# A change to a kernel

A Trainium2 kernel in raw Bass. Each change is traced through the code before it is run; then its result is given, and at the end why.

## The inputs

From the reference program:

~~~python
D_MODEL = 1024
BATCH = 1
SEQ = 256
DEPTH = 2
HEAD_DIM = 64
N_HEADS = D_MODEL // HEAD_DIM
N_KV_HEADS = 4
GROUP = N_HEADS // N_KV_HEADS
ROPE_THETA = 10000.0
RMS_EPS = 1e-6
NEG_INF = -1e30
POS_INF = 1e30
IDX_HEADS = 8
IDX_DIM = HEAD_DIM
DSA_TOPK = 256
DSA_Q_BLOCK = 128
CMP_LEN = 32
CMP_STRIDE = 16
CMP_HIDDEN = 256
SLC_LEN = 64
SLC_TOPN = 16
WINDOW = 512
NSA_Q_BLOCK = 64
N_NSA_BRANCH = 3
D_FF = 256 * ((8 * D_MODEL // 3 + 255) // 256)
N_EXPERTS = 8
TOP_K_EXPERTS = 2
D_FF_EXPERT = 7 * D_MODEL // 2
N_A_LAYERS = max(1, DEPTH // 2)
N_B_LAYERS = DEPTH - N_A_LAYERS
N_DENSE_LAYERS = (DEPTH + 1) // 2
N_MOE_LAYERS = DEPTH // 2
A_WIDTHS = (N_HEADS * HEAD_DIM, N_KV_HEADS * HEAD_DIM, N_KV_HEADS * HEAD_DIM, IDX_HEADS * IDX_DIM, IDX_DIM, IDX_HEADS)
A_IN = sum(A_WIDTHS)
B_IN = N_HEADS * HEAD_DIM + N_NSA_BRANCH * N_HEADS
KV_WIDTH = 2 * N_NSA_BRANCH * N_KV_HEADS * HEAD_DIM
F32 = jnp.float32
DEPTH_2 = 1
GRID_W = 64
CTX_LEN = 256
D_MIX = D_MODEL
def setup_inputs(seed=0):
    out = dict(first_inputs(seed))
    for name, value in second_inputs(seed + 1).items():
        if name != "x":
            out[name + "_2"] = value
    return out
def setup_inputs(seed=0):
    import zlib
    import numpy as np
    out = dict(_drawn_inputs(seed))
    spreads = {}
    factors = {'kv_gain': 3.488,
     'b_kv_ada': 8.0,
     'g_post_ffn_2': 4.748,
     'conv_b_2': 8.0,
     'mlstm_skip_2': 3.585,
     'b_router_group_2': 2.72,
     'b_router_expert_2': 8.0}
    for name, (base, spread) in spreads.items():
        noise = np.random.default_rng([zlib.crc32(name.encode()), seed]).standard_normal(out[name].shape)
        drawn = base * np.exp(spread * noise) if base else spread * noise
        out[name] = jnp.asarray(drawn.astype(out[name].dtype))
    for name, factor in factors.items():
        out[name] = (out[name] * factor).astype(out[name].dtype)
    return out
~~~

## The kernel

This version passes the check below. Parts that the changes do not touch are left out, as marked.

~~~python
import math
from contextlib import ExitStack
import numpy as np
import concourse.bass as bass
from concourse import mybir
F32 = mybir.dt.float32
I32 = mybir.dt.int32
ACT = mybir.ActivationFunctionType
ALU = mybir.AluOpType
AX = mybir.AxisListType.X
P = 128
D = 1024
KT = D // P
T = 256
NT = T // P
HD = 64
NH = 16
NKV = 4
IDX_H = 8
TOPK = 64
NCMP = 15
# ... lines 22 to 33 left out
SCALE = HD ** -0.5
# ... lines 35 to 60 left out
def program(nc, A, out):
    with ExitStack() as ctx:
        def sb(name, shape, dt=F32):
            return ctx.enter_context(nc.sbuf_tensor(name, shape, dt))
        def sem(name):
            return ctx.enter_context(nc.semaphore(name))
# ... lines 67 to 75 left out
        uT = sb("uT", [P, KT, T])
        sq = sb("sq", [P, KT, T])
        xn = sq
        root = sb("root", [P, T])
        rstd = sb("rstd", [P, T])
        trig = sb("trig", [P, 2, T])
        cact = sb("cact", [P, 3 * KT])
        mods = sb("mods", [P, 96 + 16 + 96])
        gsc = sb("gsc", [P, 10 * KT])
        arena = sb("arena", [P, 11296 + NPACK2])
        tmp = sb("tmp", [P, 2, 512])
        cols = sb("cols", [P, 96])
        small = sb("small", [P, 12, 48])
        psum = ctx.enter_context(nc.psum_tensor("psum", [P, 8, 512], F32))
        def pk(name, *dims):
            o, w = OFF[name]
            ap = pack[:, o:o + w]
            if dims:
                ap = ap.rearrange(f"p (a b) -> p a b", a=dims[0])
            return ap
        def ar(o, n):
            return arena[:, o:o + n]
# ... lines 98 to 102 left out
        qT = ar(1024, 2048).rearrange("p (a n) -> p a n", a=8)
# ... lines 104 to 113 left out
        oT = ar(8192, 2048).rearrange("p (a n) -> p a n", a=8)
# ... lines 115 to 137 left out
        uf = ar(10272, 1024).rearrange("p (a n) -> p a n", a=4)
        pack2 = ar(11296, NPACK2)
        act2 = uT.rearrange("p a n -> p (a n)").rearrange("p (a n) -> p a n", a=4)
        v2 = sq.rearrange("p a n -> p (a n)").rearrange("p (a n) -> p a n", a=4)
# ... lines 142 to 152 stand in the diff
        t1r = bdv.rearrange("p (s n) -> p s n", s=2)
        prer, br_ = b3v(tmp[:, 0]), b3v(tmp[:, 1])
        top8 = sb("top8", [P, 8])
        s_pack = sem("pack_in"); s_pos = sem("pos_in"); s_x = sem("x_in")
# ... lines 157 to 159 left out
        s_row = sem("modulation_row"); s_rowc = sem("modulation_row_taken")
        class Mix:
            def __init__(self, tag, E, F, N, nland, tab):
# ... lines 163 to 175 left out
                flat = uT.rearrange("p a n -> p (a n)")
# ... lines 177 to 185 left out
        by_token = sq.rearrange("p a n -> p (a n)").rearrange("p (t n) -> p t n", t=NT)
        res = sem("results")
        act_took = sem("act_took"); dve_took = sem("dve_took")
        vec = sem("vector_steps")
        consts = sem("consts_ready")
        s_cact = sem("c_activated")
        s_hT = sem("h_ready")
        s_ang = sem("angles_ready"); s_trig = sem("trig_ready")
        s_sq = sem("squares_ready"); s_norm = sem("normed"); s_part = sem("blocks_scaled")
# ... lines 195 to 202 stand in the diff
        s_xb = sem("windows_ready")
        s_top = sem("top_found"); s_e = sem("top_exponential"); s_lg = sem("gates_by_token")
        s_a = sem("choices_ready"); s_tab = sem("tables_ready")
        s_fin = sem("final_rows")
# ... lines 207 to 214 left out
        ident = pk("ident")
        stream, state = [], {"slot": 0}
        landed = [0] * NSLOT
        place, freed = {}, {}
        def add(name, src, a, b, rel=None, slot=None):
# ... lines 220 to 285 left out
        took_sem = {"A": act_took, "V": dve_took}
        seen = {"A": 0, "V": 0}
        mark = {}
        def open_job(pe, label, who):
            n = len(jobs)
            if n >= len(RR):
                _, w, k = jobs[n - len(RR)]
                pe.wait_ge(took_sem[w], k)
            taken[who] += 1
            jobs.append((label, who, taken[who]))
            mark.setdefault(label, []).append((took_sem[who], taken[who]))
            return psum[:, RR[n % len(RR)], :], mark[label][-1]
        def next_job(eng, label, who):
            n = [i for i, j in enumerate(jobs) if j[1] == who][seen[who]]
            assert jobs[n][0] == label, (jobs[n], label)
            seen[who] += 1
            eng.wait_ge(res, n + 1)
            return psum[:, RR[n % len(RR)], :]
        def b3(ap, a):
# ... lines 305 to 323 stand in the diff
            return mods[:, KT * i:KT * i + KT]
        def M2(i, which):
            return mods[:, 112:208].rearrange("p (a w) -> p a w", w=2)[:, KT * i:KT * i + KT, which]
        ctx_sq = ar(6160, 2048).rearrange("p (k n) -> p k n", k=KT)
        root_c, rstd_c = trig[:, 0, :], trig[:, 1, :]
# ... lines 329 to 334 left out
        def _(pe):
            def chunk(name):
                slot, val, a, b = place[name]
                pe.wait_ge(land[slot], val)
                return ring[:, slot, 0:a * b].rearrange("p (a b) -> p a b", a=a)
            def column_sums(n, acc, base):
                pe.wait_ge(s_acc, n)
                for j in range(4):
                    mm = pe.matmul(psum[:, 0, base + j:base + j + 1], acc[:, P * j:P * j + P], ones[:, 0:1],
# ... lines 344 to 369 stand in the diff
                norm.n += 1
                pe.wait_ge(s_sq, norm.n)
                for k in range(KT):
                    mm = pe.matmul(b[:, 0:T], ones[:], sq[:, k, :], start=(k == 0), stop=(k == KT - 1))
                mm.then_inc(res, 1)
            norm.n = 0
            def proj(label, who, wt, c0, nblk, X, rows=P, last=False, kt=KT):
                b, took = open_job(pe, label, who)
# ... lines 378 to 402 left out
            def rope_unit(kind, r):
                pe.wait_ge(*mark["raw"][r])
# ... lines 405 to 408 left out
                elif kind in ("dup", "vdup"):
                    for j in range(2):
                        for m in (("dup", "rotdup") if kind == "dup" else ("dup",)):
                            b, _ = open_job(pe, m, "V")
                            for i in range(2):
                                mm = pe.matmul(b[:, T * i:T * i + T], pk(f"{m}{i}"), src[:, j, :], start=True, stop=True)
                            mm.then_inc(res, 1)
                else:
                    for m in ("dup0", "rotdup0"):
# ... lines 418 to 462 stand in the diff
                    pe.wait_ge(s_hid, half + h + 1)
                    if h % 2 == 0:
                        down.w = dchunk()
                    for f in range(2):
                        for j in range(KT):
                            st = h == 0 and f == 0
                            mm = pe.matmul(psum[:, 4 + j // 2, T * (j % 2):T * (j % 2) + T],
                                           down.w[:, 2 * (h % 2) + f, P * j:P * j + P], hid[:, h % 2, f, :],
                                           start=(st and j % 2 == 0),
                                           stop=(h == ntot - 1 and f == 1), skip_group_check=True)
                    mm.then_inc(s_dn, 1)
                for h in range(ntot):
                    if h % 2 == 0:
                        ffn.g = names[h // 2][0]()
                    if half + h >= 2:
                        pe.wait_ge(s_sg, half + h - 1)
# ... lines 479 to 485 left out
                    if half + h >= 2:
                        pe.wait_ge(s_hid, half + h - 1)
# ... lines 488 to 497 left out
            def settle():
                pe.wait_ge(act_took, taken["A"])
                pe.wait_ge(dve_took, taken["V"])
            def zero_sums():
                for i in range(4):
                    pe.matmul(psum[:, 4 + i, :], zeros[:], pk("causal"), start=True, stop=False,
                              skip_group_check=True)
# ... lines 505 to 535 left out
            def gather(M):
                N = M.N
# ... lines 538 to 544 left out
            def first_mixture():
                M = mix[0]
                N, CH = M.N, M.CH
                wg, wu = (slot_view(M.slots[r], KT, 512) for r in range(2))
                wd = slot_view(M.slots[2], 4, D)
                def clear_y():
                    for i in range(2):
                        pe.matmul(psum[:, 2 + i, 0:1], zeros[:], zeros[:, 0:1], start=True, stop=False,
                                  skip_group_check=True)
# ... lines 554 to 611 left out
            def second_mixture():
                M = mix[1]
                N = M.N
# ... lines 615 to 630 left out
                with pe.Fori(0, last + 1) as q:
# ... lines 632 to 634 left out
                    for f in range(4):
                        for k in range(KT):
                            for hc in range(2):
                                o = P * f + HD * hc
                                mm = pe.matmul(psum[HD * hc:HD * hc + HD, 0, N * f:N * f + N], w[:, k, o:o + HD],
                                               M.xg[:, k, :], start=(k == 0), stop=(k == KT - 1),
                                               skip_group_check=True)
                    mm.then_inc(M.g, 1)
                    w = chunk_of(q, 1)
                    for f in range(4):
                        for k in range(KT):
                            for hc in range(2):
                                o = P * f + HD * hc
                                mm = pe.matmul(psum[HD * hc:HD * hc + HD, 1, N * f:N * f + N], w[:, k, o:o + HD],
                                               M.xg[:, k, :], start=(k == 0), stop=(k == KT - 1),
                                               skip_group_check=True)
# ... lines 651 to 659 left out
                    for f in range(4):
                        for half in range(2):
                            mm = pe.matmul(psum[HD * half:HD * half + HD, 2 + half, :], M.hidden[:, 0, N * f:N * f + N],
                                           w[:, f, 512 * half:512 * half + 512], start=(f == 0), stop=(f == 3),
                                           skip_group_check=True)
# ... lines 665 to 674 left out
            c2 = cact[:, KT:3 * KT].rearrange("p (k a) -> p k a", a=2)
# ... lines 676 to 710 left out
            for t in range(NT):
                L = P * (t + 1)
                for h in range(IDX_H):
                    b, _ = open_job(pe, "I", "A")
                    r = (h % 2) * HD
                    pe.matmul(b[:, 0:L], iqT[r:r + HD, h // 2, P * t:P * t + P], ikd[r:r + HD, 0:L],
                              start=True, stop=True).then_inc(res, 1)
# ... lines 718 to 724 stand in the diff
                    proj("mix", "V", w, 256 * i, 2, oT)
                    if i == 1:
                        frees(f"wout.{n}")
                    if 2 * n + i:
# ... lines 729 to 731 left out
            settle()
            pe.wait_ge(s_norm, 2)
            ffn(static_names("ffn", 6), 0, HALVES0, uT)
# ... lines 735 to 770 left out
            pe.wait_ge(*mark["w1"][1])
# ... lines 772 to 792 left out
            w = chunk("wq.2")
            tokproj("gates", "A", w, 0, 48, uT)
            frees("wq.2")
            rope_unit("pair", 15)
            pe.wait_ge(s_rope, 16)
            pe.wait_ge(*mark["vc"][0])
            pe.wait_ge(*mark["v"][2])
            attention("nsa",
                      [lambda r, g, L: kcT[r:r + HD, g, :], lambda r, g, L: kd[r:r + HD, 1, g, 0:L],
# ... lines 802 to 815 stand in the diff
            settle()
            zero_sums()
            first_mixture()
            pe.wait_ge(s_y, 2)
            w = chunk("ctx2")
            for t in range(NT):
                for g in range(2):
                    b, _ = open_job(pe, "xT", "V")
# ... lines 824 to 856 left out
            pe.wait_ge(*mark["uf"][1])
            pe.wait_ge(*mark["cw"][1])
# ... lines 859 to 865 left out
            pe.wait_ge(*mark["ab"][3])
# ... lines 867 to 877 left out
            pe.wait_ge(*mark["xm"][3])
# ... lines 879 to 933 left out
            units = mlstm_units()
            for s in range(len(units) + 3):
# ... lines 936 to 952 left out
                if s >= 3:
# ... lines 954 to 957 left out
                    pe.wait_ge(*mark["sT"][u])
# ... lines 959 to 972 left out
            pe.wait_ge(*mark["fT"][1])
            for n in range(2):
                w = chunk(f"out2.{n}")
                for i in range(2):
                    b, _ = open_job(pe, "y", "A")
                    for jj in range(2):
                        for k in range(KT):
                            X = sq[:, k, :] if k < 4 else uf[:, k - 4, :]
# ... lines 981 to 1002 left out
        def _(act):
            def copy_job(label, dst, view):
                b = next_job(act, label, "A")
                act.activation(dst, view(b), ACT.Copy).then_inc(act_took, 1)
            def norm(X, ready):
# ... lines 1008 to 1011 left out
                act.activation(sq[:], X[:], ACT.Square).then_inc(s_sq, 1)
                b = next_job(act, "ms", "A")
                act.activation(root[:], b[:, 0:T], ACT.Sqrt, bias=epsc[:, 0:1]).then_inc(act_took, 1)
            norm.n = 0
            def shift(dst, s, signal=None):
                for k in range(KT):
                    shift.n += 1
                    act.wait_ge(s_part, shift.n)
                    ins = act.activation(dst[:, k, :], dst[:, k, :], ACT.Identity, bias=s[:, k:k + 1])
                if signal is not None:
                    ins.then_inc(signal, 1)
            shift.n = 0
            def raws(r, rows=P, n=2):
                if r >= 2:
# ... lines 1026 to 1059 stand in the diff
                    if half + h >= 2:
                        act.wait_ge(s_hid, half + h - 1)
                    act.activation(sg[:, h % 2], b3(psum[:, h % 2, :], 2), ACT.Silu).then_inc(s_sg, 1)
            def top(n):
                act.wait_ge(s_top, n)
                act.activation(small[:, 5:7, 0:1], small[:, 5:7, 0:1], ACT.Exp).then_inc(s_e, 1)
# ... lines 1066 to 1075 left out
            def inputs(M):
                act.activation(M.xg[:, 0:4, :], psum[:, 0, 0:4 * M.N].rearrange("p (k n) -> p k n", k=4),
                               ACT.Copy).then_inc(M.xgA, 1)
            def by_slot(M):
                act.activation(rows_by_slot[0:M.N, 0:512], psum[0:M.N, 2, :], ACT.Copy).then_inc(M.yA, 1)
            def first_mixture():
                M = mix[0]
                N, CH = M.N, M.CH
# ... lines 1084 to 1086 left out
                with act.Fori(0, last + 1) as q:
# ... lines 1088 to 1092 left out
                    act.activation(M.sums[:, 0:4, :], psum[:, 2, 0:4 * N].rearrange("p (k n) -> p k n", k=4),
                                   ACT.Copy).then_inc(M.ytA, 1)
# ... lines 1095 to 1098 left out
            def second_mixture():
                M = mix[1]
                act.sem_inc(M.yA, 1)
# ... lines 1102 to 1113 left out
            act.dma_start(posi[:], A["positions"][0:1, :].to_broadcast([P, T])).then_inc(s_pos, 16)
# ... lines 1115 to 1120 left out
            act.activation(trig[:], ang[:, 0:2, :], ACT.Sin).then_inc(s_trig, 1)
# ... lines 1122 to 1127 left out
            for t in range(NT):
                L = P * (t + 1)
                for h in range(IDX_H):
# ... lines 1131 to 1134 left out
                    act.activation(rel[:, i % 2, 0:L], b[:, 0:L], ACT.Relu).then_inc(act_took, 1)
# ... lines 1136 to 1210 left out
            units = mlstm_units()
            for s in range(len(units) + 2):
                if s < len(units):
# ... lines 1214 to 1218 left out
                    act.activation(score[:, s % 3, 0:s1 - s0], b[:, 0:s1 - s0], ACT.Exp,
                                   bias=small[:, 4, 16 + 8 * t + j:17 + 8 * t + j]).then_inc(act_took, 1)
                if s >= 2:
# ... lines 1222 to 1225 left out
                    if u >= 2:
                        act.wait_ge(*mark["num"][u - 2])
                    b = next_job(act, "sT", "A")
                    act.activation(probT[:, u % 2, 0:n, :], b3(b, 4)[:, 0:n, :], ACT.Copy).then_inc(act_took, 1)
            act.wait_ge(s_var, 1)
            act.activation(cols[:, 0:8], cols[:, 0:8], ACT.Sqrt, bias=epsc[:, 0:1]).then_inc(s_std, 1)
# ... lines 1232 to 1237 left out
            act.activation(small[:, 5:7, 0:4], small[:, 5:7, 0:4], ACT.Exp).then_inc(s_e, 1)
            act.wait_ge(s_top, 3)
            act.activation(small[:, 5:7, 0:1], small[:, 5:7, 0:1], ACT.Exp).then_inc(s_e, 1)
# ... lines 1241 to 1245 left out
        def _(dve):
            count = {}
            def V(ins, s=None):
                s = s or vec
                count[s] = count.get(s, 0) + 1
                ins.then_inc(s, 1)
                dve.wait_ge(s, count[s])
            def N(ins, s):
                count[s] = count.get(s, 0) + 1
                ins.then_inc(s, 1)
            tt, ts, stt = dve.tensor_tensor, dve.tensor_scalar, dve.scalar_tensor_tensor
            def scaled(dst, X, g, r):
                for k in range(KT):
                    stt(dst[:, k, :], X[:, k, :], g[:, k:k + 1], r, ALU.mult, ALU.mult).then_inc(s_part, 1)
            def norm(n, X, outs):
                dve.wait_ge(*mark["ms"][n])
# ... lines 1262 to 1287 left out
            def rope_dup(dst, names=("dup", "rotdup"), n=2):
# ... lines 1289 to 1291 left out
                b = next_job(dve, names[1], "V")
                V(tt(b3(tmp[:, 0, 0:w], n), b3(b[:, 0:w], n), bc(trig[:, 1, :], n), ALU.mult), dve_took)
                return tt(dst, b3(tmp[:, 0, 0:w], n), b3(tmp[:, 1, 0:w], n), ALU.add)
            def residual(gate, before=None):
                for i in range(4):
                    if before:
                        before(i)
                    b = next_job(dve, "mix", "V")
                    V(stt(hT[:, 2 * i, :], b[:, 0:T], gate[:, 2 * i:2 * i + 1], hT[:, 2 * i, :], ALU.mult, ALU.add))
# ... lines 1301 to 1334 stand in the diff
                    dve.wait_ge(s_u, half + h + 1)
                    if half + h >= 2:
                        dve.wait_ge(s_dn, half + h - 1)
                    N(tt(hid[:, h % 2], sg[:, h % 2], b3(psum[:, 2 + h % 2, :], 2), ALU.mult), s_hid)
# ... lines 1339 to 1345 left out
            def selection(M, step):
                iota = pk("iota")[:, 0:M.N]
                for t in range(NT):
                    ins = ts(M.pick[:, t, :], iota, cols[:, G1 + t:G1 + t + 1], None, ALU.is_equal)
                step(ins)
                for t in range(NT):
                    ins = stt(M.pick[:, t, :], iota, cols[:, G2 + t:G2 + t + 1], M.pick[:, t, :], ALU.is_equal, ALU.add)
                ins.then_inc(M.sel, 1)
            def inputs(M):
                dve.tensor_copy(M.xg[:, 4:8, :], psum[:, 1, 0:4 * M.N].rearrange("p (k n) -> p k n", k=4)).then_inc(M.xgV, 1)
            def weights_by_slot(M, S, step):
                step(stt(tmp[0:S, 0, :], grow[0:S], slot_no[0:S], wrow[0:S], ALU.is_equal, ALU.mult))
                tt(M.selG[0:S, :], tmp[0:S, 0, 0:T], tmp[0:S, 0, T:2 * T], ALU.add).then_inc(M.selg, 1)
                ts(slot_no, slot_no, float(M.N), None, ALU.add).then_inc(M.v, 1)
            def first_mixture():
                M = mix[0]
                N, CH, STEPS = M.N, M.CH, 4
                V(dve.tensor_copy(slot_no, pk("part")))
                selection(M, V)
                dve.sem_inc(M.s, 1)
# ... lines 1366 to 1368 left out
                with dve.Fori(0, last + 1) as q:
                    k = [0]
                    def step(ins):
                        k[0] += 1
                        ins.then_inc(M.v, 1)
# ... lines 1374 to 1396 left out
            def second_mixture():
                M = mix[1]
                N, STEPS = M.N, 4
                S = 2 * N
# ... lines 1401 to 1404 left out
                dve.sem_inc(M.selg, 1)
                dve.sem_inc(M.yV, 1)
# ... lines 1407 to 1409 left out
                with dve.Fori(0, last + 1) as q:
                    k = [0]
                    def step(ins):
                        k[0] += 1
                        ins.then_inc(M.v, 1)
# ... lines 1415 to 1430 left out
            def add_sums(gate):
                for j in range(KT):
                    ins = stt(hT[:, j, :], psum[:, 4 + j // 2, T * (j % 2):T * (j % 2) + T], gate[:, j:j + 1], hT[:, j, :],
# ... lines 1434 to 1444 left out
            def top2(m, lg, factor=None):
                M = mix[m]
                E, N = M.E, M.N
# ... lines 1448 to 1489 left out
            def windows(n, src, pe_cols):
                v = src.rearrange("p g (m r) -> p r g m", r=16)
                for half in range(2):
                    for hb in range(2):
                        p0 = HD * half
                        dst = xb[p0:p0 + HD, 8 * hb:8 * hb + 8, :, :]
                        ins = []
                        for j in range(8):
                            ins = ts(dst[:, j], v[p0:p0 + HD, 2 * j + half, :, hb:hb + NCMP],
# ... lines 1499 to 1531 left out
            dve.sem_inc(s_ang, 1)
# ... lines 1533 to 1546 left out
            for t in range(NT):
                L = P * (t + 1)
                for h in range(IDX_H):
                    i = IDX_H * t + h
                    dve.wait_ge(*mark["I"][i])
# ... lines 1552 to 1585 left out
            dve.sem_inc(s_rope, 1)
# ... lines 1587 to 1592 left out
            dve.wait_ge(*mark["w1"][0])
            windows(1, vcd.rearrange("p (g n) -> p g n", g=4), pk("pe_v"))
            b = next_job(dve, "kc", "V")
            V(dve.tensor_copy(kcT, b3(b[:, 0:60], 4)), dve_took)
            b = next_job(dve, "vc", "V")
            V(dve.tensor_copy(vc[0:NCMP], b3(b[0:NCMP, 0:256], 4)), dve_took)
            for i in range(4):
# ... lines 1600 to 1609 stand in the diff
            gain(G(8), M2(4, 0), pk("g_pre_ffn"))
            V(tt(G(9), M2(5, 0), pk("g_post_ffn"), ALU.mult))
            b = next_job(dve, "router", "V")
            lg = small[:, 0:2, 32:32 + E1]
            V(dve.tensor_copy(lg, b[:, 0:2 * E1].rearrange("p (t n) -> p t n", t=2)), dve_took)
# ... lines 1615 to 1621 left out
            dve.sem_inc(s_ctxT, 1)
            dve.wait_ge(*mark["ms"][4])
            V(dve.reciprocal(rstd[:], root[:]))
            for k in range(KT):
                ins = stt(uT[:, k, :], hT[:, k, :], pk("final_gain")[:, k:k + 1], rstd[:], ALU.mult, ALU.mult)
# ... lines 1627 to 1630 left out
            dve.wait_ge(*mark["msc"][0])
# ... lines 1632 to 1637 left out
            for i, bd in enumerate((bdq, bdk, bdv)):
                for j in range(MH):
                    ins = tt(bd[:, P * j:P * j + P].rearrange("p (m o) -> p m o", o=4),
# ... lines 1641 to 1643 left out
            dve.wait_ge(*mark["uf"][1])
# ... lines 1645 to 1685 left out
            for j in range(8):
                if j >= 2:
                    dve.wait_ge(*mark["c0"][j - 2])
                if j == 0:
                    dve.wait_ge(*mark["ktok"][1])
                for t in range(NT):
                    ins = ts(kw[:, j % 2, t, :], ktok[:, t, j % 4, :], wk[:, 8 * t + j:8 * t + j + 1], None, ALU.mult)
# ... lines 1693 to 1707 left out
            units = mlstm_units()
            for s in range(len(units) + 3):
                if s < len(units):
# ... lines 1711 to 1714 left out
                    V(stt(prob[:, s % 3, 0:s1 - s0], b[:, 0:s1 - s0], M_SCALE, score[:, s % 3, 0:s1 - s0], ALU.mult, ALU.mult,
                          accum_out=cols[:, 80 + s % 4:81 + s % 4]), dve_took)
# ... lines 1717 to 1927 left out
    L = dict(constants())
    for n in ("attn_gain", "ffn_gain", "kv_gain", "final_gain", "b_ada", "b_kv_ada", "b_ada_2"):
        L[n] = col(x[n])
    for n in ("g_pre_mix", "g_post_mix", "g_pre_ffn", "g_post_ffn"):
        L[n] = col(x[n + "_2"])
# ... lines 1933 to 1960 left out
    A = {n: nc.dram_tensor(f"in_{n}", a.shape, mybir.dt.from_np(a.dtype), kind="ExternalInput").ap()
         for n, a in arrays.items()}
# ... lines 1963 to 1966 left out
~~~

## The check

Each version is built for the chip and then run in the instruction-level simulator with its race detector on. The run must end, and the outputs must be finite and agree with the reference within bounds. A version can fail by a data race, a semaphore race, a deadlock, NaN or inf, wrong values, a read of memory that it has not written, or a refusal by the build. The simulator fills memory that was never written with NaN and refuses most reads of bytes that still belong to an earlier tile. The race detector takes semaphore waits and drains, with what follows from them, as order. Queue order serves between TensorE's matmuls and transposes, except in the row-tile case below; on another engine it does not order a compute instruction's write after an earlier compute instruction's read, whatever the distance. It also counts as data races, when nothing orders them, two engines on one PSUM bank and 32-partition quadrant, reads included; two matmuls from different row tiles of one tiling mode into one bank and quadrant; and two Pool instructions in which different Q7 cores both read or both write the same 16 partitions, the cores being counted from each operand's start partition. A wait on an engine's compute instruction covers its earlier compute instructions. Most reads of SBUF or PSUM bytes last written under another tensor's name are refused, padding included.

## Change 1, to the kernel above

~~~diff
--- before.py
+++ after.py
@@ -142,11 +142,17 @@
         score = sb("score", [P, 3, T])
         prob = sb("prob", [P, 3, T])
         probT = sb("probT", [P, 2, 2, P])
-        nmx = sb("nmx", [P, 4])
-        rsum = sb("rsum", [P, 4])
-        rinv = sb("rinv", [P, 4])
+        nmx = sb("nmx", [P, 3, 4])
+        rsum = sb("rsum", [P, 4, 4])
+        rinv = sb("rinv", [P, 4, 4])
         gates = sb("gates", [P, NT, 48])
         iw = sb("iw", [P, NT, 8])
+        flat = uT.rearrange("p a n -> p (a n)")
+        expo = [sq.rearrange("p a n -> p (a n)")[:, 1024 * i:1024 * i + 1024] for i in range(2)] + [flat[:, 0:1024]]
+        expoT = [flat[:, 1024:2048], ar(3072, 1024)]
+        rows_o = ar(11296, 2048).rearrange("p (t n) -> p t n", t=NT)
+        part_o = rstd
+        mod_rows = [tmp[:, 0, :], tmp[:, 1, :], ar(512, 512), trig.rearrange("p a n -> p (a n)")]
         bdv = probT.rearrange("p i j n -> p (i j n)")
         bdq, bdk = tmp[:, 0], tmp[:, 1]
         igr, lfr = score[:, 0:2], prob[:, 0:2]
@@ -195,8 +201,10 @@
         s_sqc = sem("context_squares"); s_normc = sem("context_normed")
         s_rope = sem("roped")
         s_relused = sem("relu_used")
-        s_scored = sem("scored"); s_exp = sem("exponentials"); s_prob = sem("probs_normed")
-        s_pv = sem("pv_done"); s_otook = sem("heads_taken")
+        s_qk = sem("scores_done"); s_scored = sem("scored"); s_exp = sem("exponentials")
+        s_turn = sem("exponentials_turned"); s_turned = sem("turned_copied")
+        s_pv = sem("pv_done"); s_pvread = sem("pv_read"); s_o = sem("rows_combined")
+        s_oT = sem("heads_turned"); s_otook = sem("heads_taken")
         s_mod = sem("mods_ready")
         s_g = sem("gate_done"); s_u = sem("up_done"); s_sg = sem("silu_done")
         s_hid = sem("hidden_ready"); s_dn = sem("down_done"); s_y = sem("y_taken")
@@ -305,19 +313,24 @@
             return ap.rearrange("p (a n) -> p a n", a=a)
         def bc(ap, a):
             return ap.rearrange("p (a n) -> p a n", a=1).to_broadcast([ap.shape[0], a, ap.shape[1]])
-        ATT = {"dsa": 32, "nsa": 96}
-        att_base = {"dsa": 0, "nsa": 32}
+        att_base = {"dsa": 0, "nsa": 8}
+        att_items = {"dsa": 0, "nsa": 8}
         def att_units(kind):
             if kind == "dsa":
-                return [(h, t, 0, P * (t + 1)) for h in range(NH) for t in range(NT)]
-            return [(h, t, b, NCMP if b == 0 else P * (t + 1)) for h in range(NH) for t in range(NT) for b in range(3)]
+                return [(g, t, 0, P * (t + 1)) for g in range(NKV) for t in range(NT)]
+            return [(g, t, b, NCMP if b == 0 else P * (t + 1)) for g in range(NKV) for t in range(NT) for b in range(3)]
+        def head_at(j):
+            return j // 2 + 2 * (j % 2)
+        def score_banks(u):
+            b = 1 + 2 * (u % 2)
+            return psum[:, b:b + 2, :].rearrange("p b (i n) -> p (b i) n", i=2)
+        def turned(w, nk):
+            return psum[0:w, 6:6 + nk, :]
         cw = ar(3072, 1024).rearrange("p (i g n) -> p i g n", i=2, g=4)
         abv = ar(1024, 2048).rearrange("p (t c g n) -> p t c g n", t=2, c=2, g=4)
         M_SCALE = DH ** -0.5
         def srange(j, t):
             return (0, P * (t + 1)) if j < MH else (P * t, T)
-        def row_at(c):
-            return HD * (c % 2) + 32 * (c // 2 % 2)
         def mlstm_units():
             return [(j, t) for j in range(8) for t in range(NT)]
         def M(i):
@@ -344,26 +357,29 @@
                                    start=True, stop=True)
                 mm.then_inc(s_sums, 1)
             def ada2_step(s):
-                p, k = s // 16, s % 16 // 2
-                if p < 6 and s % 2 == 0:
+                p, i = s // 6, s % 6
+                if not 1 <= i <= 4:
+                    return
+                for k in (2 * i - 2, 2 * i - 1):
                     if k == 0:
-                        ada2_step.w = [chunk(f"ada2.{c}") for c in (2 * p, 2 * p + 1)]
-                        if p >= 2:
-                            pe.wait_ge(s_rowc, 2 * p - 2)
-                    for i in range(2):
-                        r = row_at(2 * p + i)
-                        mm = pe.matmul(psum[r:r + 2, 0, :], c2[:, k, :], ada2_step.w[i][:, k, :], start=(k == 0),
+                        ada2_step.w = [chunk(f"ada2.{3 * p + x}") for x in range(3)]
+                        if p:
+                            pe.wait_ge(s_rowc, 3 * p)
+                    for x in range(3):
+                        mm = pe.matmul(psum[32 * x:32 * x + 2, 0, :], c2[:, k, :], ada2_step.w[x][:, k, :], start=(k == 0),
                                        stop=(k == KT - 1), skip_group_check=True)
                         if k == KT - 1:
                             mm.then_inc(s_row, 1)
-                            freed[f"ada2.{2 * p + i}"] = (s_row, 2 * p + i + 1)
-                if s >= 18 and (s - 18) % 16 < 2:
-                    c = (s - 18) // 16 * 2 + (s - 18) % 16
-                    r = row_at(c)
+                            freed[f"ada2.{3 * p + x}"] = (s_row, 3 * p + x + 1)
+            def ada2_columns():
+                pe.wait_ge(s_rowc, 12)
+                for x in range(3):
                     b, _ = open_job(pe, "acol", "V")
-                    pe.wait_ge(s_rowc, c + 1)
-                    for j in range(4):
-                        mm = pe.transpose(b[:, 2 * j:2 * j + 2], tmp[r:r + 2, 0, P * j:P * j + P], ident[r:r + 2, r:r + 2])
+                    r = 32 * x
+                    for p in range(4):
+                        for j in range(4):
+                            mm = pe.transpose(b[:, 8 * p + 2 * j:8 * p + 2 * j + 2], mod_rows[p][r:r + 2, P * j:P * j + P],
+                                              ident[r:r + 2, r:r + 2])
                     mm.then_inc(res, 1)
             def norm():
                 b, _ = open_job(pe, "ms", "A")
@@ -418,45 +434,61 @@
                         b, _ = open_job(pe, m, "V")
                         pe.matmul(b[:, 0:T], pk(m)[0:HD, :], src[0:HD, 0, :], start=True, stop=True).then_inc(res, 1)
             def attention(kind, ks, vs, extra=None):
-                units = att_units(kind)
-                base = att_base[kind]
-                pt = {}
-                for s in range(len(units) + 3):
-                    if s < len(units):
-                        h, t, br, L = units[s]
-                        b, _ = open_job(pe, "S", "V")
-                        r = (h % 2) * HD
-                        pe.matmul(b[:, 0:L], qT[r:r + HD, h // 2, P * t:P * t + P], ks[br](r, h // 4, L),
-                                  start=True, stop=True).then_inc(res, 1)
-                    if extra:
-                        extra(s)
-                    if 2 <= s < len(units) + 2:
-                        h, t, br, L = units[s - 2]
-                        b, pt[s - 2] = open_job(pe, "T", "A")
-                        pe.wait_ge(s_prob, base + s - 1)
-                        for j in range(-(-L // P)):
-                            w = min(P, L - P * j)
-                            mm = pe.transpose(b[0:w, P * j:P * j + P], prob[:, (s - 2) % 3, P * j:P * j + w], ident)
-                        mm.then_inc(res, 1)
-                    if s >= 3:
-                        u = s - 3
-                        h, t, br, L = units[u]
-                        pair = h // 2
-                        first = (h % 2 == 0 and t == 0 and br == 0)
-                        if first and pair >= 2:
-                            pe.wait_ge(s_otook, base_pair(kind) + pair - 1)
-                        pe.wait_ge(*pt.pop(u))
-                        nbr = 1 if kind == "dsa" else 3
-                        r = (h % 2) * HD
-                        o = psum[r:r + HD, 6 + pair % 2, P * t:P * t + P]
-                        nk = -(-L // P)
-                        for j in range(nk):
-                            w = min(P, L - P * j)
-                            mm = pe.matmul(o, vs[br](w, j, h // 4), probT[0:w, u % 2, j, :],
-                                           start=(br == 0 and j == 0), stop=(br == nbr - 1 and j == nk - 1))
-                        mm.then_inc(s_pv, 1)
-            def base_pair(kind):
-                return 0 if kind == "dsa" else NH // 2
+                units, base, items = att_units(kind), att_base[kind], att_items[kind]
+                n = len(units)
+                def scores(u):
+                    g, t, br, L = units[u]
+                    for hh in range(4):
+                        h, r = 4 * g + hh, HD * (hh % 2)
+                        mm = pe.matmul(psum[:, 1 + 2 * (u % 2) + hh % 2, T * (hh // 2):T * (hh // 2) + L],
+                                       qT[r:r + HD, h // 2, P * t:P * t + P], ks[br](r, g, L), start=True, stop=True)
+                    mm.then_inc(s_qk, 1)
+                def turns(u):
+                    g, t, br, L = units[u]
+                    nk, w = -(-L // P), min(P, L)
+                    pe.wait_ge(s_exp, base + u + 1)
+                    x = expo[u % 3].rearrange("p (j n) -> p j n", j=4)
+                    out = turned(w, nk).rearrange("p a (c n) -> p (a c) n", n=P)
+                    for j in range(4):
+                        for i in range(nk):
+                            mm = pe.transpose(out[:, nk * j + i, :], x[:, j, P * i:P * i + w], ident)
+                    mm.then_inc(s_turn, 1)
+                def products(u):
+                    g, t, br, L = units[u]
+                    nk, w = -(-L // P), min(P, L)
+                    pe.wait_ge(s_turned, base + u + 1)
+                    if base + u:
+                        pe.wait_ge(s_pvread, base + u)
+                    x = expoT[u % 2][0:w, 0:4 * P * nk].rearrange("p (c n) -> p c n", n=P)
+                    for j in range(4):
+                        hh = head_at(j)
+                        for i in range(nk):
+                            for half in range(2):
+                                mm = pe.matmul(psum[HD * half:HD * half + HD, 5, HD * hh:HD * hh + HD],
+                                               x[:, nk * j + i, HD * half:HD * half + HD], vs[br](w, i, g),
+                                               start=(i == 0), stop=(i == nk - 1), skip_group_check=True)
+                    mm.then_inc(s_pv, 1)
+                def heads(g):
+                    pe.wait_ge(s_o, items + 2 * g + 2)
+                    for i in range(2):
+                        for t in range(NT):
+                            mm = pe.transpose(psum[:, 1 + g, T * i + P * t:T * i + P * t + P],
+                                              rows_o[:, t, T * g + P * i:T * g + P * i + P], ident)
+                    mm.then_inc(s_oT, 1)
+                settle()
+                for s in range(n + 2):
+                    if s < n:
+                        scores(s)
+                        if extra:
+                            extra(s)
+                    if s >= 2:
+                        products(s - 2)
+                    if 1 <= s < n + 1:
+                        turns(s - 1)
+                    if s == n:
+                        for g in range(NKV - 1):
+                            heads(g)
+                heads(NKV - 1)
             def ffn(names, half, ntot, X):
                 def down(h):
                     dchunk = names[h // 2][2]
@@ -718,7 +750,7 @@
             pe.wait_ge(*mark["v"][0])
             attention("dsa", [lambda r, g, L: kd[r:r + HD, 0, g, 0:L]],
                       [lambda w, j, g: vt[0:w, 0, j, HD * g:HD * g + HD]])
-            pe.wait_ge(s_otook, 8)
+            pe.wait_ge(s_otook, 4)
             for n in range(2):
                 w = chunk(f"wout.{n}")
                 for i in range(2):
@@ -802,14 +834,14 @@
                        lambda r, g, L: kd[r:r + HD, 2, g, 0:L]],
                       [lambda w, j, g: vc[0:w, g, :], lambda w, j, g: vt[0:w, 0, j, HD * g:HD * g + HD],
                        lambda w, j, g: vt[0:w, 1, j, HD * g:HD * g + HD]], ada2_step)
-            ada2_step(99)
-            pe.wait_ge(s_otook, 16)
+            pe.wait_ge(s_otook, 8)
             for n in range(2):
                 w = chunk(f"bout.{n}")
                 for i in range(2):
                     proj("mix", "V", w, 256 * i, 2, oT)
                 frees(f"bout.{n}")
             norm()
+            ada2_columns()
             pe.wait_ge(s_norm, 4)
             router(uT, "router", E1)
             routing(0, uT)
@@ -1026,34 +1058,43 @@
                     act.wait_ge(s_rope, r - 1)
                 copy_job("raw", raw[0:rows, r % 2, 0:n, :], lambda b: b3(b, 2)[0:rows, 0:n, :])
             def attention(kind):
-                units, base = att_units(kind), att_base[kind]
-                nbr = 1 if kind == "dsa" else 3
-                for s in range(len(units) + 3):
-                    if s < len(units):
-                        h, t, br, L = units[s]
-                        act.wait_ge(s_scored, base + s + 1)
-                        act.activation(prob[:, s % 3, 0:L], score[:, s % 3, 0:L], ACT.Exp, bias=nmx[:, s % 4:s % 4 + 1],
-                                       accum_out=rsum[:, s % 4:s % 4 + 1]).then_inc(s_exp, 1)
-                    if kind == "nsa" and s >= 16 and s % 16 < 2:
-                        c = s // 16 * 2 - 2 + s % 16
-                        r = row_at(c)
-                        act.wait_ge(s_row, c + 1)
-                        if c >= 4:
-                            act.wait_ge(*mark["acol"][c - 4])
-                        act.activation(tmp[r:r + 2, 0, :], psum[r:r + 2, 0, :], ACT.Copy).then_inc(s_rowc, 1)
-                    if 2 <= s < len(units) + 2:
-                        u = s - 2
-                        h, t, br, L = units[u]
-                        b = next_job(act, "T", "A")
-                        if base + u >= 2:
-                            act.wait_ge(s_pv, base + u - 1)
-                        w = min(P, L)
-                        n = -(-L // P)
-                        act.activation(probT[0:w, u % 2, 0:n, :], b3(b, 4)[0:w, 0:n, :], ACT.Copy).then_inc(act_took, 1)
-                    if s >= 3 and (s - 3) % (4 * nbr) == 4 * nbr - 1:
-                        pair = (s - 3) // (4 * nbr)
-                        act.wait_ge(s_pv, base + s - 2)
-                        act.activation(oT[:, pair, :], psum[:, 6 + pair % 2, 0:T], ACT.Copy).then_inc(s_otook, 1)
+                units, base, heads = att_units(kind), att_base[kind], {"dsa": 0, "nsa": 4}[kind]
+                n = len(units)
+                def exponentials(u):
+                    L = units[u][3]
+                    x = expo[u % 3].rearrange("p (j n) -> p j n", j=4)
+                    act.wait_ge(s_scored, base + u + 1)
+                    for j in range(4):
+                        hh = head_at(j)
+                        ins = act.activation(x[:, j, 0:L], x[:, j, 0:L], ACT.Exp, bias=nmx[:, u % 3, j:j + 1],
+                                             accum_out=rsum[:, u % 4, hh:hh + 1])
+                    ins.then_inc(s_exp, 1)
+                def turned_copy(u):
+                    L = units[u][3]
+                    nk, w = -(-L // P), min(P, L)
+                    act.wait_ge(s_turn, base + u + 1)
+                    act.activation(expoT[u % 2][0:w, 0:4 * P * nk].rearrange("p (a n) -> p a n", a=nk), turned(w, nk),
+                                   ACT.Copy).then_inc(s_turned, 1)
+                def row_copy(c):
+                    r = 32 * (c % 3)
+                    act.wait_ge(s_row, c + 1)
+                    act.activation(mod_rows[c // 3][r:r + 2, :], psum[r:r + 2, 0, :], ACT.Copy).then_inc(s_rowc, 1)
+                def heads_copy(g):
+                    act.wait_ge(s_oT, heads + g + 1)
+                    act.activation(oT[:, 2 * g:2 * g + 2, :], b3(psum[:, 1 + g, :], 2), ACT.Copy).then_inc(s_otook, 1)
+                for s in range(n + 1):
+                    if s < n:
+                        exponentials(s)
+                    if s >= 1:
+                        turned_copy(s - 1)
+                    if kind == "nsa":
+                        if s % 6 == 5:
+                            row_copy(s // 6 * 3)
+                            row_copy(s // 6 * 3 + 1)
+                        if s % 6 == 0 and s:
+                            row_copy(s // 6 * 3 - 1)
+                for g in range(NKV):
+                    heads_copy(g)
             def silu(half, n):
                 for h in range(n):
                     act.wait_ge(s_g, half + h + 1)
@@ -1301,34 +1342,49 @@
                     V(stt(hT[:, 2 * i + 1, :], b[:, T:2 * T], gate[:, 2 * i + 1:2 * i + 2], hT[:, 2 * i + 1, :],
                           ALU.mult, ALU.add), dve_took)
                 dve.sem_inc(s_hT, 1)
-            def ada2_columns(c):
-                b = next_job(dve, "acol", "V")
-                m = mods[:, 112 + 8 * c:120 + 8 * c].rearrange("p (a b) -> p a b", b=2)
-                bias = pk("b_ada_2")[:, 4 * c:4 * c + 4].rearrange("p (a b) -> p a b", b=1).to_broadcast([P, 4, 2])
-                V(tt(m, b[:, 0:8].rearrange("p (a b) -> p a b", b=2), bias, ALU.add), dve_took)
+            def ada2_columns():
+                for x in range(3):
+                    b = next_job(dve, "acol", "V")
+                    m = mods[:, 112:208].rearrange("p (c x j w) -> p c x j w", c=4, x=3, j=4)[:, :, x]
+                    bias = pk("b_ada_2").rearrange("p (c x j) -> p c x j", c=4, x=3)[:, :, x]
+                    for w in range(2):
+                        ins = tt(m[:, :, :, w], b[:, 0:32].rearrange("p (c j w) -> p c j w", c=4, j=4)[:, :, :, w], bias, ALU.add)
+                    V(ins, dve_took)
             def attention(kind, masks, gate=None):
                 units, base = att_units(kind), att_base[kind]
-                for s in range(len(units) + 1):
+                nbr = 3 if gate is not None else 1
+                def scored(u):
+                    g, t, br, L = units[u]
+                    dve.wait_ge(s_qk, base + u + 1)
+                    x = expo[u % 3].rearrange("p (j n) -> p j n", j=4)[:, :, 0:L]
+                    V(stt(x, score_banks(u)[:, :, 0:L], SCALE, bc(masks[br][:, t, 0:L], 4), ALU.mult, ALU.add))
+                    N(dve.tensor_reduce(nmx[:, u % 3, :], x, AX, ALU.max, negate=True), s_scored)
+                def combine(u):
+                    g, t, br, L = units[u]
+                    dve.wait_ge(s_pv, base + u + 1)
+                    r = rinv[:, u % 4, :]
+                    V(dve.reciprocal(r, rsum[:, u % 4, :]))
+                    if gate is not None:
+                        gt = gate[:, t, 12 * g:12 * g + 12].rearrange("p (h c) -> p h c", c=3)[:, :, br]
+                        if br == 0:
+                            V(stt(r, r, pk("cmp01", NT)[:, t, 0:1], gt, ALU.mult, ALU.mult))
+                        else:
+                            V(tt(r, r, gt, ALU.mult))
+                    rb = r.rearrange("p (h o) -> p h o", o=1).to_broadcast([P, 4, HD])
+                    pv = psum[:, 5, 0:4 * HD].rearrange("p (h o) -> p h o", h=4)
+                    o = rows_o[:, t, T * g:T * g + T]
+                    if br == 0:
+                        V(tt(o.rearrange("p (h o) -> p h o", h=4), pv, rb, ALU.mult), s_pvread)
+                    else:
+                        V(tt(part_o.rearrange("p (h o) -> p h o", h=4), pv, rb, ALU.mult), s_pvread)
+                        V(tt(o, o, part_o[:], ALU.add))
+                    if br == nbr - 1:
+                        dve.sem_inc(s_o, 1)
+                for s in range(len(units) + 2):
                     if s < len(units):
-                        h, t, br, L = units[s]
-                        b = next_job(dve, "S", "V")
-                        V(stt(score[:, s % 3, 0:L], b[:, 0:L], SCALE, masks[br][:, t, 0:L], ALU.mult, ALU.add), dve_took)
-                        V(dve.tensor_reduce(nmx[:, s % 4:s % 4 + 1], score[:, s % 3, 0:L], AX, ALU.max, negate=True), s_scored)
-                    if kind == "nsa" and s >= 18 and (s - 18) % 16 < 2:
-                        ada2_columns((s - 18) // 16 * 2 + (s - 18) % 16)
-                    if s >= 1:
-                        u = s - 1
-                        h, t, br, L = units[u]
-                        dve.wait_ge(s_exp, base + u + 1)
-                        r = rinv[:, u % 4:u % 4 + 1]
-                        V(dve.reciprocal(r, rsum[:, u % 4:u % 4 + 1]))
-                        if gate is not None:
-                            V(tt(r, r, gate[:, t, 3 * h + br:3 * h + br + 1], ALU.mult))
-                        p = prob[:, u % 3, 0:L]
-                        if kind == "nsa" and br == 0:
-                            V(stt(p, p, r, pk("cmp01", NT)[:, t, :], ALU.mult, ALU.mult), s_prob)
-                        else:
-                            V(ts(p, p, r, None, ALU.mult), s_prob)
+                        scored(s)
+                    if s >= 2:
+                        combine(s - 2)
             def ffn_static(half, n):
                 for h in range(n):
                     dve.wait_ge(s_sg, half + h + 1)
@@ -1600,10 +1656,9 @@
                 V(rope_pair(qT[:, 2 * i:2 * i + 2, :], raw[:, i % 2], mark["raw"][12 + i]), s_rope)
             dve.wait_ge(*mark["gates"][0])
             attention("nsa", [pk("cmpneg", NT), causal, causal], gates)
-            ada2_columns(10)
-            ada2_columns(11)
             residual(M(8))
             norm(3, hT, [(uT, G(4))])
+            ada2_columns()
             gain(G(5), M2(1, 0), pk("g_pre_mix"))
             gain(G(6), M2(1, 1), pk("g_pre_mix"))
             V(tt(G(7), M2(2, 0), pk("g_post_mix"), ALU.mult))
~~~

### Trace

1. Hunks in order.
- Buffers: `nmx` becomes [P,3,4], `rsum` and `rinv` become [P,4,4]. New views: `expo` (two halves of `sq`, first half of `uT`), `expoT` (second half of `uT`, arena 3072..4096), `rows_o` (arena 11296..13344), `part_o = rstd`, `mod_rows` (`tmp`, arena 512..1024, `trig`).
- Semaphores: `s_qk`, `s_turn`, `s_turned`, `s_pvread`, `s_o`, `s_oT` added; `s_prob` removed.
- Units: one per (group, t, branch), 8 for dsa and 24 for nsa. Scores use banks 1-4, products bank 5, turns banks 6-7.
- PE `ada2_step` takes three chunks per pass in bank 0; `ada2_columns` is three jobs after `norm()`.
- PE attention is rewritten; `s_otook` thresholds become 4 and 8.
- ACT: exponentials in place, turned copies, row copies, head copies.
- DVE: `scored`, `combine` and a regrouped `ada2_columns`, called after norm 3.

2. Head order. Scores go to bank `1 + 2 * (u % 2) + hh % 2`, column `T * (hh // 2)`. `score_banks` merges (b i), so j=0,1,2,3 holds hh=0,2,1,3, and `head_at` gives 0,2,1,3. `nmx` is indexed by j on both engines, while `rsum` is written at `hh` and combined in hh order. Product columns are `HD * hh`. The gate view at `12 * g` with c=3 gives 3h+br. These agree.

3. Row tiles. Even hh reads rows 0-63 and lands in bank 1 or 3; odd hh reads rows 64-127 and lands in bank 2 or 4. Do two row tiles share a bank? Not for any u, since the parity of hh fixes the bank parity. Products start at partition 0 for w=15 and w=128 alike, so there is one row position in bank 5.

4. Score bank reuse. `scores(2)` overwrites banks 1 and 2. On PE, step 1 ended with `turns(0)`, which waited for `s_exp` base+1. ACT waited for `s_scored`, and DVE's PSUM read was waited for by V before the reduce. At a middle step, scores(12) follows turns(10). The order holds.

5. `expo`, three slots. `scored(3)` writes slot 0 after `s_qk` base+4. PE issued `turns(0)` before scores(3), and a wait on a PE instruction covers its earlier ones. `turns(0)` had waited for the exponentials, so ACT's read of `nmx` slot 0 is finished too. `rsum` slot 0 is rewritten by exponentials(4), behind scored(4); combine(0) stands at DVE step 2, and V waited for its reciprocal. Closed.

6. Turns and products. PE step s runs scores(s), products(s-2), turns(s-1). products(s-2) waits for `s_turned` base+s-1, so ACT has left banks 6-7 before turns(s-1) writes them. `expoT[u%2]` is rewritten after `s_turn` for u, behind products(u-1) and so behind products(u-2). For w=15, transposes write `psum[0:15]`, the copy reads 0:15 and the product reads `[0:w]`. For L=256, `nk * j + i` covers 0..7 over two banks. No unwritten byte is read.

7. Accumulation bits in bank 5. For one j, the halves alternate: start at i=0 on quadrants 0-1, then on 2-3, then i=1 adds. A start clears bits over the bank times the written quadrants, as the Trainium skill's PSUM page says. Does it cut an open group? The next start in a half comes with the next j, after i=nk-1 is finished. Data stays. DVE reads after `s_pv`, and the next unit's product waits for `s_pvread` base+u. At nsa u=0 that is 8, exactly dsa's count.

8. Deadlock check. DVE step s is scored(s), combine(s-2); ACT is exponentials(s), turned_copy(s-1). scores(s) precedes every wait of PE step s on unit s-1. products(s-2) needs combine(s-3), which is at DVE step s-1. At s=n, heads 0..2 need `s_o` items+2, +4, +6; the last comes from dsa unit 5 or nsa unit 17, already multiplied. heads(3) needs +8, produced by combine(n-1), after products(n-1) in step n+1. This all proceeds.

9. Head banks. heads(g) writes bank 1+g after turns(n-1) has waited for the last exponentials, so DVE is out of banks 1-4. ACT copies a bank after its `s_oT`; thresholds are 1..4, then 5..8. Later jobs follow `s_otook` 4 and 8. `settle()` clears older jobs before the first scores. The transposes place columns `T*g + P*i` into `oT[:, 2g+i]`, partitions 64*(hh%2)+d, the layout used before.

10. Combine. `stt(r, r, cmp01[:, t, 0:1], gt)` replaces a mask over 15 columns. With block 0 visible, masked entries have exponential 0; with none visible, column 0 must be 0. Windows of 32 at stride 16 make block 0 the first visible, so one column serves. The packed constants are not printed, but this follows from the meaning of the mask. The PSUM operand is the only PSUM input, and `[P,4,HD]` broadcasts are legal. `sem_inc(s_o)` follows a V wait, so the rows have landed.

11. Adaptive rows. p runs 0..3, i = 1..4 gives k = 0..7. Last matmuls fall at s=4,10,16,22. ACT copies c=0,1 at s=5, c=2 at s=6, ..., 9,10 at s=23, 11 at s=24, within `range(n + 1)` = 25. PE at s=7 waits for `s_rowc` 3, available at ACT step 6. x is one quadrant each, so starts do not clear each other. Three chunks are now held; `NSLOT` is not printed, but the ffn already walks three streams.

12. Columns. 8p+2j+w in the bank matches `(c x j w)` with sizes 4,3,4,2 = 96, and the bias matches 48. Each x has its own job, hence its own bank per row tile. Two `tt` per x; V on the last covers the first. DVE does it before `gain(G(5)...)`. The job order is mix, ms, acol on both sides.

13. Aliases. Is `uT` needed during attention? Its last printed reader is the gates projection, ahead in PE order, and norm rewrites it later. ACT rows in `tmp` and `trig` follow `s_row`, after PE waited for `s_rope` 16, so DVE has left them. `rstd` is rewritten after V waits. `trig` as `root_c` is written after a later PE job.

14. Arena 512..1024, 3072..4096 and 11296 on: most of their other owners stand in lines left out. `rows_o` overlays `pack2`, whose load and release are not printed, and `NPACK2` is not printed either. This remains unsettled, without a printed line showing a clash.

15. Space: 12+16+16 floats against 12 before, 128 bytes more per partition. Small.

16. Weighing: no fault in counts, banks, slots or bits. The riskiest new access is DVE writing `rows_o` over `pack2`, where no printed line closes the order against the load; the riskiest printed one, bank 5 reuse, is closed by `pe.wait_ge(s_pvread, base + u)`. The forecast is a pass, with the hidden overlay as the main doubt.

Verdict before the run: it passes the check (chance of passing: 75 in 100).

### Result

The version passed the check. It also gave the right result on a Trainium2 chip.

## Why change 1 passed

A near version failed with a data race:

~~~text
PsumBankConflict: PSUM bank conflict (core 0): PE WRITE(psum) and the earlier PE WRITE(psum) both use PSUM bank 3, partitions 0-31, and nothing orders them: the earlier instruction is PE instruction #2070 and engine PE is only synchronized with PE instructions through #2058. PSUM collision: two Tensor Engine matmuls from different row tiles (stationary operands at SBUF partitions 0 and 32, tiling mode 32x128) write the same PSUM bank quadrant (partitions 0-127 and 0-127) without ordering. The PE array runs different row tiles of one tiling mode concurrently; on trn2 this is NRT error 1004 (PSUM_COLLISION) at 4 or more fp32 columns per matmul and silently wrong sums at 1-2 columns.
[cut]
~~~

From that version to this one:

~~~diff
--- before.py
+++ after.py
@@ -373,12 +373,13 @@
                             freed[f"ada2.{3 * p + x}"] = (s_row, 3 * p + x + 1)
             def ada2_columns():
-                b, _ = open_job(pe, "acol", "V")
                 pe.wait_ge(s_rowc, 12)
-                for c in range(12):
-                    r = 32 * (c % 3)
-                    for j in range(4):
-                        mm = pe.transpose(b[:, 8 * c + 2 * j:8 * c + 2 * j + 2], mod_rows[c // 3][r:r + 2, P * j:P * j + P],
-                                          ident[r:r + 2, r:r + 2])
-                mm.then_inc(res, 1)
+                for x in range(3):
+                    b, _ = open_job(pe, "acol", "V")
+                    r = 32 * x
+                    for p in range(4):
+                        for j in range(4):
+                            mm = pe.transpose(b[:, 8 * p + 2 * j:8 * p + 2 * j + 2], mod_rows[p][r:r + 2, P * j:P * j + P],
+                                              ident[r:r + 2, r:r + 2])
+                    mm.then_inc(res, 1)
             def norm():
                 b, _ = open_job(pe, "ms", "A")
@@ -1343,8 +1344,11 @@
                 dve.sem_inc(s_hT, 1)
             def ada2_columns():
-                b = next_job(dve, "acol", "V")
-                m = mods[:, 112:208].rearrange("p (a b) -> p a b", b=2)
-                bias = pk("b_ada_2").rearrange("p (a b) -> p a b", b=1).to_broadcast([P, 48, 2])
-                V(tt(m, b[:, 0:96].rearrange("p (a b) -> p a b", b=2), bias, ALU.add), dve_took)
+                for x in range(3):
+                    b = next_job(dve, "acol", "V")
+                    m = mods[:, 112:208].rearrange("p (c x j w) -> p c x j w", c=4, x=3, j=4)[:, :, x]
+                    bias = pk("b_ada_2").rearrange("p (c x j) -> p c x j", c=4, x=3)[:, :, x]
+                    for w in range(2):
+                        ins = tt(m[:, :, :, w], b[:, 0:32].rearrange("p (c j w) -> p c j w", c=4, j=4)[:, :, :, w], bias, ALU.add)
+                    V(ins, dve_took)
             def attention(kind, masks, gate=None):
                 units, base = att_units(kind), att_base[kind]
~~~

The easiest place to break was `ada2_columns` on PE. Its modulation rows sit at partitions `r = 32 * x`, so its transposes use row tiles 0, 32 and 64. The deciding rule, in the PSUM page and in the message, is that two row tiles of one tiling mode must not write one bank and quadrant unordered.

Here `for x in range(3)` opens a fresh job, `b, _ = open_job(pe, "acol", "V")`. All sixteen transposes into one `b` then share one `r`, and `psum[:, RR[n % len(RR)], :]` moves to the next entry. The entries of `RR` are not printed.

The near version opened one job and ran `for c in range(12)` with `r = 32 * (c % 3)`, so consecutive c values wrote one bank from partitions 0, 32 and 64. The message reports bank 3 with stationary operands at partitions 0 and 32, mode 32x128. It names no source line, but these transposes fit it: their two-row operands start at partitions 0, 32 and 64, their outputs span partitions 0-127, and they are the only PE writes that the repair changes. The DVE side follows with three jobs of 32 columns.

Elsewhere the same rule is met by `1 + 2 * (u % 2) + hh % 2`, which gives rows 0-63 and rows 64-127 separate score banks. Reuse of bank 5 is held by `pe.wait_ge(s_pvread, base + u)`.

The trace in hindsight. The forecast was right. Step 12 decided it with "its own bank per row tile", and step 3 did the same for the scores. Recounted: `s_rowc` 3 is due at PE step 7 and reached at ACT step 6; row copies end at s=24 inside 25 trips; the three small tensors grow from 12 to 44 floats, 128 bytes per partition.

Step 11 left the three held chunks to an unprinted `NSLOT`, step 12 rested on the unprinted `RR`, step 10 on the unprinted mask constants, and step 14 left `rows_o` over `pack2` open. The pass in the simulator settles these for its checks, and the right result on the chip agrees.

To carry over. When small transposes or matmuls of one tiling mode from operands at different 32-partition starts are packed into one PSUM bank, check that each row tile gets its own bank or quadrant, or that a wait or an explicit drain stands between the tiles.
